# A change to a kernel

A Trainium2 kernel in raw Bass. Each change is traced through the code before it is run; then its result is given, and at the end why.

## The inputs

From the reference program:

~~~python
D_MODEL = 1024
BATCH = 1
SEQ = 512
DEPTH = 1
DEC_BATCH = 1
DEC_SEQ = 1024
PAST_LEN = 128
HEAD_DIM = 64
N_Q_A = 8
N_KV_A = 2
GROUP_A = N_Q_A // N_KV_A
N_HEADS_B = 8
WIDTH_A = N_Q_A * HEAD_DIM
WIDTH_B = N_HEADS_B * HEAD_DIM
MIX_WIDTH = WIDTH_A + WIDTH_B
KV_WIDTH_A = N_KV_A * HEAD_DIM
IN_PROJ_WIDTH = WIDTH_A + 2 * KV_WIDTH_A + 3 * WIDTH_B
Q_BLOCK = 128
GRID_W = 64
ROPE_AXIS_DIM = HEAD_DIM // 2
ROPE_THETA = 10000.0
NA_KH = 8
NA_KW = 16
D_FF = 2816
CONV_W = 3
PLE_DIM = 256
EPS = 1e-6
kernel_name = "hymba_gqa_natten_convffn_ple_encoder"
_drawn_inputs = setup_inputs
def setup_inputs(seed: int = 0) -> dict:
    key = jax.random.key(seed)
    ks = jax.random.split(key, 24)
    f32 = jnp.float32
    def nrm(k, shape, scale):
        return jax.random.normal(k, shape, f32) * scale
    def gain(k, shape):
        return 1.0 + 0.05 * jax.random.normal(k, shape, f32)
    return {
        "x_prompt": nrm(ks[0], (BATCH, SEQ, D_MODEL), 1.0),
        "x_sample": nrm(ks[1], (DEC_BATCH, DEC_SEQ, D_MODEL), 1.0),
        "p_prompt": nrm(ks[2], (DEPTH, BATCH, SEQ, PLE_DIM), 1.0),
        "p_sample": nrm(ks[3], (DEPTH, DEC_BATCH, DEC_SEQ, PLE_DIM), 1.0),
        "attn_norm": gain(ks[4], (DEPTH, D_MODEL)),
        "w_in": nrm(ks[5], (DEPTH, D_MODEL, IN_PROJ_WIDTH), D_MODEL ** -0.5),
        "q_norm_a": gain(ks[6], (DEPTH, HEAD_DIM)),
        "k_norm_a": gain(ks[7], (DEPTH, HEAD_DIM)),
        "rpb_b": nrm(ks[8], (DEPTH, N_HEADS_B, 2 * NA_KH - 1, 2 * NA_KW - 1), 0.1),
        "out_norm_a": gain(ks[9], (DEPTH, WIDTH_A)),
        "out_norm_b": gain(ks[10], (DEPTH, WIDTH_B)),
        "w_out": nrm(ks[11], (DEPTH, MIX_WIDTH, D_MODEL), MIX_WIDTH ** -0.5),
        "ffn_norm": gain(ks[12], (DEPTH, D_MODEL)),
        "w_up": nrm(ks[13], (DEPTH, D_MODEL, 2 * D_FF), D_MODEL ** -0.5),
        "conv_w": nrm(ks[14], (DEPTH, CONV_W, 2 * D_FF), CONV_W ** -0.5),
        "conv_b": nrm(ks[15], (DEPTH, 2 * D_FF), 0.02),
        "w_down": nrm(ks[16], (DEPTH, D_FF, D_MODEL), D_FF ** -0.5),
        "ple_norm": gain(ks[17], (DEPTH, D_MODEL)),
        "w_ple_gate": nrm(ks[18], (DEPTH, D_MODEL, D_MODEL), D_MODEL ** -0.5),
        "w_ple": nrm(ks[19], (DEPTH, PLE_DIM, D_MODEL), PLE_DIM ** -0.5),
        "final_norm": gain(ks[20], (D_MODEL,)),
    }
def setup_inputs(seed=0):
    import zlib
    import numpy as np
    out = dict(_drawn_inputs(seed))
    spreads = {}
    factors = {'conv_b': 4.965, 'ple_norm': 21.724}
    for name, (base, spread) in spreads.items():
        noise = np.random.default_rng([zlib.crc32(name.encode()), seed]).standard_normal(out[name].shape)
        drawn = base * np.exp(spread * noise) if base else spread * noise
        out[name] = __import__('jax').numpy.asarray(drawn.astype(out[name].dtype))
    for name, factor in factors.items():
        out[name] = (out[name] * factor).astype(out[name].dtype)
    return out
~~~

## The kernel

This version passes the check below. Parts that the changes do not touch are left out, as marked.

~~~python
from contextlib import ExitStack
import numpy as np
import concourse.bass as bass
from concourse import mybir
F32 = mybir.dt.float32
F32R = mybir.dt.float32r
ALU = mybir.AluOpType
ACT = mybir.ActivationFunctionType
AXX = mybir.AxisListType.X
P = 128
D = 1024
KT = D // P
TP, TS = 512, 1024
T = TP + TS
GT = 512
G = T // GT
DH = 64
NPAIR_A, NPAIR_B = 4, 4
# ... lines 19 to 23 left out
GRID = 64
NA_KH, NA_KW = 8, 16
RPB_R, RPB_C = 2 * NA_KH - 1, 2 * NA_KW - 1
NEG = 2.0 ** 100
QSCALE = 1.0 / np.sqrt(DH)
N_IN = 18
# ... lines 30 to 38 left out
NA_TILES = 5
ITEMS = 24
# ... lines 41 to 44 left out
NA_ROWS, NA_COLS, VROWS = 8, 16, 4
NA_WIDE = P // VROWS
NA_LEFT = [min(max(NA_COLS * t - NA_KW // 2, 0), GRID - NA_WIDE) for t in range(GRID // NA_COLS)]
BLOCK_KEYS = VROWS * GRID
VBLOCKS = T // BLOCK_KEYS
KEY_BLOCKS = [(0, 2), (2, 3), (3, 3)]
TAB_BLOCK0 = [1, 1, 0]
TAB_ROWS, TAB_COLS = 4 * VROWS, NA_WIDE + NA_COLS
RPB_PADDED = (NA_ROWS + TAB_ROWS - 1, NA_COLS + TAB_COLS - 1)
# ... lines 54 to 56 left out
    _, g, t, _ = item(m)
    if kind == "A":
        return (0, TP) if g == 0 else (TP, TS)
    block, n = KEY_BLOCKS[g]
# ... lines 61 to 63 left out
V_FIRST = ITEMS - 1
def build(nc, a):
    ctx = ExitStack()
    with ctx:
        def sem(name):
            return ctx.enter_context(nc.semaphore(name))
        base = ((nc.sbuf_base + 31) // 32) * 32
        KB = 1024
# ... lines 72 to 85 left out
        tok_std = c("tok_std", [24])
        tok_r = c("tok_r", [24])
# ... lines 88 to 91 left out
        ident = c("ident", [P])
# ... lines 93 to 100 left out
        NH = c("NH", [KT, T], F32R)
        NL = c("NL", [KT, T], F32R)
        WH = c("WH", [2, D], F32R)
        WL = c("WL", [2, D], F32R)
        raw = c("raw", [2, D])
# ... lines 106 to 108 left out
        H = c("H", [KT, T])
        X0 = c.at
        END = nc.sbuf_usable_end
        def over(name, t, shape, dt=F32R, plus=0):
            return nc.alloc_sbuf_tensor_at(name, [P] + list(shape), dt, offset=t + plus)
# ... lines 114 to 133 left out
        obh = c("obh", [T], F32R)
# ... lines 135 to 140 stand in the diff
        QA0, KHA0, KLA0 = (c(name, [T]) for name in ("QA0", "KHA0", "KLA0"))
# ... lines 142 to 145 left out
        VA = [nc.alloc_sbuf_tensor_at(f"VA{s}", [P, T // P, DH], F32, offset=value_home + 3 * KB * s) for s in range(2)]
        c = Region(value_home + 12 * KB)
        probs_home = c.at
# ... lines 149 to 155 stand in the diff
        PR = c("PR", [2, 3 * P])
# ... lines 157 to 160 left out
        vraw = c("vraw", [T])
# ... lines 162 to 172 left out
        to = c("to", [2, 2, GT])
# ... lines 174 to 181 left out
        AH = c("AH", [4, GT], F32R)
# ... lines 183 to 188 left out
        RING = [RB[:, 0], RB[:, 1], RB[:, 2], RB[:, 3], EX[:, 2], EX[:, 3]]
# ... lines 190 to 204 left out
        ps = ctx.enter_context(nc.psum_tensor("ps", [P, 8, GT], F32))
        def flat(t):
            return t.rearrange("p a b -> p (a b)")
        def at_least(eng, s, v):
            if not isinstance(v, int) or v > 0:
                eng.wait_ge(s, v)
        def cols(g, n=GT):
            return slice(g * n, (g + 1) * n)
        c_ld = sem("c_ld")
        w_ld = [sem("w_ld0"), sem("w_ld1")]
        w_sc = sem("w_sc")
        w_hi = sem("w_hi")
        w_lo = sem("w_lo")
        w_done = sem("w_done")
# ... lines 219 to 227 left out
        def load_weight(sp, n, slot, wait=True, row=None):
# ... lines 229 to 241 left out
        def split_hi(act, n, slot, scaled, more=0):
# ... lines 243 to 252 left out
        def three_pass(out, wh, wl, xh, xl, first, last, onto=False):
            nc.tensor.matmul(out, wh, xh, start=first, stop=False, skip_group_check=onto)
            nc.tensor.matmul(out, wh, xl, start=False, stop=False, skip_group_check=onto)
            return nc.tensor.matmul(out, wl, xh, start=False, stop=last, skip_group_check=onto)
        def project(out, slot, g, ks=range(KT), first=True, last=True):
# ... lines 258 to 261 left out
        st_mm, st_std, st_r, st_bc, st_ok = (sem(f"st_{x}") for x in ("mm", "std", "r", "bc", "ok"))
# ... lines 263 to 271 left out
            mm.then_inc(st_mm, 1)
# ... lines 273 to 281 stand in the diff
                pe.wait_ge(st_ok, free)
            for j in range(4):
                col = tok_r[:, 4 * b + j:4 * b + j + 1].to_broadcast([P, P])
                mm = nc.tensor.transpose(ps[:, bank, cols(j, P)], col, ident[:, :])
            mm.then_inc(st_bc, 1)
# ... lines 287 to 290 left out
        x_sq, x_acc, x_hi, x_lo = (sem(f"x_{x}") for x in ("sq", "acc", "hi", "lo"))
        p_rdy = sem("p_rdy")
        a_ev, b_ev = sem("a_ev"), sem("b_ev")
        q_sq, q_low, q_mean, q_std, q_rec, q_n, q_part, q_fin, blk_ok = (
            sem(f"q_{x}") for x in ("sq", "low", "mean", "std", "rec", "n", "part", "fin", "blk"))
        q_cos = sem("q_cos")
# ... lines 297 to 312 stand in the diff
                 ("ones_half", ones_half), ("final_g", final_g), ("convw", convw), ("convb", convb)]
        def group_ready(eng, n, g):
            if g == 2:
                eng.wait_ge(w_done, n + 1)
            elif isinstance(n, int) and n < 2:
                eng.wait_ge(p_rdy, 2 * g + n + 1)
# ... lines 319 to 325 left out
        def first_part_ready(eng, by_part, whole, n, k):
            if k == KT - 1:
                eng.wait_ge(whole, n + 1)
            else:
                eng.wait_ge(by_part, 2 * k + n + 1)
        POOLED = KT - 2
        def s1_sync(sp):
            def load_x(g, k):
                at_least(sp, x_lo, KT * (g - 1) + k + 1)
                at_least(sp, x_sq, KT * (g - 1) + k + 1)
# ... lines 336 to 345 left out
            def store_plain(i, slot):
                row = ROW[i, slot]
                if PART[i, slot] == "v":
                    sp.wait_ge(HALF_EV[slot], 3 * (i + 1))
                    nc.sync.dma_start(a["qkv"][row], (ob if slot else oa)[:]).then_inc(HALF_ST[slot], 16)
                else:
# ... lines 352 to 358 stand in the diff
                    if is_key:
                        nc.sync.dma_start(a["qkl"][row], low[:].bitcast(F32)).then_inc(HALF_ST[slot], 16)
            def store_head(i):
# ... lines 362 to 372 stand in the diff
                    store_head(i - 1)
                store_plain(i, 1)
                if i == 2:
                    sp.wait_ge(x_sq, KT * G)
                    sp.wait_ge(x_acc, (POOLED - 1) * G)
                    nc.sync.dma_start(mask_in[:], a["in_na_mask"]).then_inc(mk_ld, 16)
# ... lines 379 to 381 left out
                if i == NA_TILES + 1:
                    sp.wait_ge(mk_st, 16)
                    sp.wait_ge(st_h, 32 * NA_TILES)
                    sp.wait_ge(q_mean, 3 * NA_TILES)
                    sp.wait_ge(q_fin, 3 * NA_TILES)
                    sp.wait_ge(x_lo, KT * G)
# ... lines 388 to 394 stand in the diff
            pool.sem_inc(w_sc, 2)
# ... lines 396 to 423 left out
        def s1_tensor(pe):
            SUMBANK, ROWBANK = 6, 7
            def sums(g):
                pe.wait_ge(x_acc, (POOLED - 1) * (g + 1))
                pe.wait_ge(x_sq, KT * (g + 1))
                for j in range(4):
                    out = ps[:, SUMBANK, j:j + 1]
                    nc.tensor.matmul(out, accx[:, g % 2, cols(j, P)], ones_d[:, 0:1], start=True, stop=False)
                    nc.tensor.matmul(out, sq_direct[g][:, 0, cols(j, P)], ones_d[:, 0:1], start=False, stop=False)
# ... lines 433 to 439 stand in the diff
            def main(i, g, second):
                n = i * 2 + second
                if g == 0:
                    pe.wait_ge(w_lo, n + 1)
                at_least(pe, b_ev if second else a_ev, (i - 1) * 3 + g + 1)
                signal_group(project(ps[:, 3 * second + g, :], second, g), g)
# ... lines 446 to 450 left out
            def first_body():
# ... lines 452 to 476 left out
                mm.then_inc(w_done, 1)
                sums(2)
# ... lines 479 to 484 stand in the diff
                main(i, 1, 0)
                mean(i - 1, 1)
                main(i, 2, 0)
# ... lines 488 to 490 left out
                main(i, 2, 1)
            first_body()
            body(1)
# ... lines 494 to 503 stand in the diff
                nc.scalar.dma_start(raw[:, n, :], a["w"][n]).then_inc(w_ld[n], 16)
            for name, t in SMALL:
                nc.scalar.dma_start(plain_view(t), a[name]).then_inc(c_ld, 16)
            act.wait_ge(begun, 1)
            nc.scalar.activation(warm[:], warm[:], ACT.Copy).then_inc(begun, 1)
# ... lines 509 to 541 left out
            def high_plain(i, slot):
# ... lines 543 to 545 left out
                for g in range(G):
                    act.wait_ge(HALF_EV[slot], 3 * i + g + 1)
                    nc.scalar.activation((obh if slot else oah)[:, cols(g)], (ob if slot else oa)[:, cols(g)], ACT.Copy,
                                         scale=-QSCALE if PART[i, slot] == "q" else 1.0).then_inc(HALF_HI[slot], 1)
            def high_head(i):
                at_least(act, st_h, 32 * i)
                for g in range(G):
# ... lines 553 to 558 stand in the diff
                    act.wait_ge(x_lo, KT * G)
                    act.wait_ge(x_acc, (POOLED - 1) * G)
                if i <= NA_TILES:
                    square(i - 1, 0)
                    square(i - 1, 1)
                    std(i - 1, 0)
# ... lines 565 to 576 stand in the diff
                    nc.scalar.activation(mask_r[:], mask_in[:], ACT.Copy).then_inc(mk_hi, 1)
            x_split(0)
            x_split(1)
            act.wait_ge(c_ld, 16 * len(SMALL))
# ... lines 581 to 587 left out
            row(1)
            rms_std(act, 3, 4, 6)
# ... lines 590 to 597 stand in the diff
            def x_low(g):
                for k in range(KT):
                    dve.wait_ge(x_hi, KT * g + k + 1)
                    nc.vector.tensor_tensor(NL[:, k, cols(g)], xst[:, k, :], NH[:, k, cols(g)].bitcast(F32),
                                            ALU.subtract).then_inc(x_lo, 1)
                    if g == 0:
                        for n in range(2):
                            first_part_ready(dve, k_hi, w_hi, n, k)
                            part = cols(k, P)
# ... lines 607 to 650 left out
            def out_plain(i, g, slot):
# ... lines 652 to 655 left out
                dst = (ob if slot else oa)[:, cols(g)]
                r = rstd[:, cols(g)]
                if PART[i, slot] == "q":
                    dst = dst.rearrange("p (t r c) -> p r t c", r=NA_ROWS, c=NA_COLS)
                    bank, r = (x.rearrange("p (r t c) -> p r t c", r=NA_ROWS, c=NA_COLS) for x in (bank, r))
                elif ROW[i, slot] > NA_TILES:
# ... lines 662 to 667 stand in the diff
                split_lo(dve, i * 2 + 1, 1)
# ... lines 669 to 677 left out
                if head:
# ... lines 679 to 685 stand in the diff
                        low_plain(i, 0, g)
                if head:
# ... lines 688 to 693 stand in the diff
# ... lines 694 to 699 left out
# ... lines 700 to 713 stand in the diff
            dve.wait_ge(st_ok, 3)
# ... lines 715 to 732 stand in the diff
        FIRST_BLOCK = [sum(UNIT_BLOCKS[:b]) for b in range(6)]
        POOL_ADDS = [n - 1 if n == TP // P else n - 3 for n in UNIT_BLOCKS]
        FIRST_SUM = [sum(POOL_ADDS[:b]) for b in range(6)]
# ... lines 736 to 745 left out
        def every_unit(eng, phase, squares):
# ... lines 747 to 756 left out
            p = NPAIR_A - 1
# ... lines 758 to 766 stand in the diff
            return flat(ps[:, 2 * (m % 2):2 * (m % 2) + 2, :])[:, 0:w]
# ... lines 768 to 773 left out
        def places(w):
            b0, b1 = split_blocks(w)
            return sorted((kb, kn, n) for n, (kb, kn) in enumerate(b0 + b1))
        def fills(kind, p, name):
# ... lines 778 to 785 stand in the diff
            return p * 96 + 96 if kind == "A" else (p - NPAIR_A) * 32 + 48
        def load_piece(kind, name, row, s, dst, done):
            if kind == "B":
                nc.sync.dma_start(dst, piece(name, row, s)).then_inc(done, 16)
                return
            for half in range(2):
                src = a[name][bass.ds(row, 1), cols(2 * half + s, DH // 2), :].rearrange("a p n -> p (a n)")
# ... lines 793 to 807 left out
        def load_keys(kind, i, s):
            row = QROW[kind](i)[1]
            if kind == "B":
                load_both(i, 1, s, KH["B"][s][:], k_ld["B"][s])
            else:
                for half in range(2):
                    load_piece(kind, "qkh", row, s, KH[kind][s][cols(half, DH), :], k_ld[kind][s])
            load_piece(kind, "qkl", row, s, KL[kind][s][0:DH, :], k_ld[kind][s])
# ... lines 816 to 824 stand in the diff
            return t[:, (m // 2) % 2, n0 * b:n0 * b + n, cols(m % 2, P)]
        def turned_src(b, n):
            return ps[:, TBANK + b, 0:n * P].rearrange("p (a c) -> p a c", c=P)
        def turned_dst_b(m, w):
# ... lines 829 to 836 stand in the diff
# ... lines 837 to 839 left out
# ... lines 840 to 852 stand in the diff
                    step(kind, p, i, m, before, after)
            steps("B", NPAIR_A, 0, range(LAP), "A", "B")
            with eng.Fori(0, NPAIR_B - 1) as i:
                steps("B", i + NPAIR_A, i, range(LAP, ITEMS), "B", "B")
                steps("B", i + (NPAIR_A + 1), i + 1, range(LAP), "B", "B")
            steps("B", NPAIR - 1, NPAIR_B - 1, range(LAP, ITEMS), "B", None)
# ... lines 859 to 861 left out
        def s2_sync(sp):
            def load_table(i, s):
# ... lines 864 to 866 left out
                row = RPB_PADDED[1]
                for r in range(NA_ROWS):
                    src = bass.AP(tensor=a["rpb_tensor"], offset=(i * 2 + s) * (RPB_PADDED[0] * row) + row * r,
                                  ap=[[1, NA_COLS], [row, TAB_ROWS], [1, TAB_COLS]])
                    nc.sync.dma_start(TR[cols(r, NA_COLS), :, :], src).then_inc(t_ld[s], 16)
            def scored(p, s):
# ... lines 873 to 887 stand in the diff
            load_masks(0)
            load_table(0, 0)
            with sp.Fori(1, NPAIR_A) as i:
                for s in range(2):
                    scored_a(i - 1, s)
# ... lines 893 to 906 stand in the diff
                    load_queries("B", i, s)
# ... lines 908 to 915 stand in the diff
            pool.wait_ge(k_ld["A"][0], keys_landed("A", 0))
            nc.gpsimd.memset(KL["A"][0][DH:DH + 1, :], 1.0).then_inc(zeroed, 1)
        def s2_pool(pool):
# ... lines 919 to 924 stand in the diff
                pool.wait_ge(t_ld[s], (i + 1) * (16 * NA_ROWS))
                if not isinstance(i, int) or i:
                    pool.wait_ge(m_done, i * ITEMS + ((NPAIR_A - 1) * ITEMS + 12 * (s + 1)))
# ... lines 928 to 968 left out
        def s2_tensor(pe):
            def values(kind, p, s):
                pe.wait_ge(v_ld["A"], 16)
                for b in range(2):
                    pe.wait_ge(t_free[b], fills(kind, p, ("V", s)) - 1 + T_FREE)
                    pe.sem_inc(pe_passed, 1)
                    for j in range(6):
# ... lines 976 to 990 stand in the diff
# ... lines 991 to 994 left out
                left = NA_LEFT[t] * VROWS
# ... lines 996 to 998 left out
                nc.tensor.matmul(out, QS["B"][s][:, at:at + P].bitcast(F32R), keys(KH["B"][s]), start=True, stop=False)
                nc.tensor.matmul(out, Q2[s][:, at:at + P].bitcast(F32R), keys(KL["B"][s]), start=False, stop=True).then_inc(s_rdy, 1)
# ... lines 1001 to 1010 left out
                    mm = nc.tensor.matmul(ps[:, 2 * (t % 2) + c0 // GT, :], q, KH["A"][s][:, k0 + c0:k0 + c0 + GT].bitcast(F32R),
                                          start=True, stop=True)
# ... lines 1013 to 1022 left out
                nc.tensor.matmul(ps[:, 4 + kb % 2, :], KH["A"][s][:, k:k + P].bitcast(F32R), QS["A"][s][:, cols(g)].bitcast(F32R),
                                 start=True, stop=False)
# ... lines 1025 to 1029 left out
                nc.tensor.matmul(ps[:, 4 + kb % 2, :], KL["A"][s][0:DH + 1, k:k + P].bitcast(F32R), Q2A[s][0:DH + 1, cols(g)].bitcast(F32R),
                                 start=False, stop=True).then_inc(st_rdy, 1)
# ... lines 1032 to 1071 left out
                        nc.tensor.matmul(bank[cols(half, DH), 0:HALF_Q], VA[s][:, window("A", 4 * b)[0] // P + kb, :],
                                         PT[:, b % 2, kb, cols(half, HALF_Q)], start=kb == 0, stop=kb == n - 1)
# ... lines 1074 to 1082 left out
            def norm_row(kind, p, b):
# ... lines 1084 to 1088 left out
                mm.then_inc(r_rdy, 1)
            def weigh_both(p, b, m, before):
                s = b // 3
# ... lines 1092 to 1098 stand in the diff
                for kb, kn in key_blocks(w):
# ... lines 1100 to 1109 left out
            def step(kind, p, i, m, before, after):
# ... lines 1111 to 1124 left out
                if m % 4 == 0 and m:
# ... lines 1126 to 1137 stand in the diff
            values("A", 0, 1)
            max_rows(0, 0)
            pe.wait_ge(zeroed, 1)
# ... lines 1141 to 1156 stand in the diff
                nc.scalar.activation(probs(m, w), SC[:, m % 2, 0:w], ACT.Exp, bias=nmax[:, m:m + 1], scale=-1.0,
                                     accum_out=rsum[:, m:m + 1]).then_inc(e_done, 1)
            def turned(kind, p, m, b):
                _, w = window(kind, m)
                act.wait_ge(t_rdy[b], fills(kind, p, ("T", m)))
# ... lines 1162 to 1180 left out
            def step(kind, p, i, m, before, after):
# ... lines 1182 to 1193 left out
                if after is None and m in (6, 10):
                    n = OUT0 + m // 10
# ... lines 1196 to 1202 stand in the diff
                    spread_copy(p - 1, 5)
# ... lines 1204 to 1215 left out
            def square(p, g):
                act.wait_ge(o_done, p * 6 + (3 + g + 1 + O_FREE))
                act.wait_ge(o_acc, p * G + g + ACC_FREE_O)
                src = H[:, bass.ds(p, 1), cols(g)].rearrange("p a n -> p (a n)")
                nc.scalar.activation(sqo[:], src, ACT.Square).then_inc(o_sq, 1)
# ... lines 1221 to 1223 left out
            stage_left(act, 0)
# ... lines 1225 to 1239 stand in the diff
                if kind == "A":
# ... lines 1241 to 1305 left out
            def step(kind, p, i, m, before, after):
# ... lines 1307 to 1328 left out
                    out("A", p - 1, 5)
# ... lines 1330 to 1336 stand in the diff
            values(0, 0)
# ... lines 1338 to 1657 left out
        PRODUCTS = [("a", A11, "p_lo", 6, True, False), ("a", A21, "p_lo", 7, True, False), ("a", A22, "p_hi", 7, False, True),
# ... lines 1659 to 1734 left out
        def z_evicted(eng, idx, second=True):
# ... lines 1736 to 2659 left out
        block = ctx.enter_context(nc.Block())
# ... lines 2661 to 2728 left out
def layout(x):
# ... lines 2730 to 2738 left out
# ... lines 2739 to 2745 stand in the diff
    tiles += [tile(w_out[rows], P * m + k) for m in range(KT)]
# ... lines 2747 to 2769 left out
def program(nc, arrays):
# ... lines 2771 to 2776 left out
    a["qkv"] = nc.dram_tensor("qkv", (N_IN, P, T), F32, kind="Internal").ap()
# ... lines 2778 to 2783 stand in the diff
    a["in_na_mask"] = a["na_mask"]
    a["na_mask"] = nc.dram_tensor("na_mask_r", (P, T), F32, kind="Internal").ap()
# ... lines 2786 to 2796 left out
~~~

## The check

Each version is built for the chip and then run in the instruction-level simulator with its race detector on. The run must end, and the outputs must be finite and agree with the reference within bounds. A version can fail by a data race, a semaphore race, a deadlock, NaN or inf, wrong values, a read of memory that it has not written, or a refusal by the build. The simulator fills memory that was never written with NaN and refuses most reads of bytes that still belong to an earlier tile. The race detector takes semaphore waits and drains, with what follows from them, as order. Queue order serves between TensorE's matmuls and transposes, except in the row-tile case below; on another engine it does not order a compute instruction's write after an earlier compute instruction's read, whatever the distance. It also counts as data races, when nothing orders them, two engines on one PSUM bank and 32-partition quadrant, reads included; two matmuls from different row tiles of one tiling mode into one bank and quadrant; and two Pool instructions in which different Q7 cores both read or both write the same 16 partitions, the cores being counted from each operand's start partition. A wait on an engine's compute instruction covers its earlier compute instructions. Most reads of SBUF or PSUM bytes last written under another tensor's name are refused, padding included.

## Change 1, to the kernel above

~~~diff
--- before.py
+++ after.py
@@ -135,6 +135,8 @@
         sq_direct = [over("sqd0", X0, [2, GT], F32, 12 * KB), over("sqd1", X0, [2, GT], F32, 16 * KB), over("sqd2", X0, [2, GT], F32, 20 * KB)]
         qs = c("qs", [G, GT])
         qsh = nc.alloc_sbuf_tensor_at("qsh", [P, 2, GT], F32R, offset=c.at)
+        VWH, VWL = over("VWH", X0, [2, D], F32R, 6 * KB), over("VWL", X0, [2, D], F32R, 26 * KB)
+        value_out = over("value_out", X0, [6, 2 * P], F32, 14 * KB)
         accx = c("accx", [2, GT])
         assert c.at <= END
         c = Region(late)
@@ -149,7 +151,7 @@
         PT = nc.alloc_sbuf_tensor_at("PT", [P, 2, TS // P, GT], F32, offset=probs_home)
         c = Region(probs_home + 16 * KB)
         PF = nc.alloc_sbuf_tensor_at("PF", [P, 2, 3, 2 * P], F32, offset=probs_home)
-        VF = [nc.alloc_sbuf_tensor_at(f"VF{n}", [P, len(NA_LEFT), P], F32, offset=probs_home + (6 + 2 * n + 2 * (n > 2)) * KB) for n in range(VBLOCKS)]
+        VF = [nc.alloc_sbuf_tensor_at(f"VF{n}", [P, len(NA_LEFT), P], F32, offset=X0 + 2 * n * KB if n < 3 else probs_home + 2 * n * KB) for n in range(VBLOCKS)]
         lows_home = c.at
         c = Region(lows_home + 16 * KB)
         key_sum, key_part = c("key_sum", [2, GT]), c("key_part", [GT])
@@ -273,9 +275,9 @@
         def rms_std(act, call, n, bank):
             act.wait_ge(st_mm, call)
             nc.scalar.activation(tok_std[:, 0:n], ps[:, bank, 0:n], ACT.Sqrt, bias=eps[:, 0:1]).then_inc(st_std, 1)
-        def rms_recip(dve, call, n):
+        def rms_recip(dve, call, n, at=0):
             dve.wait_ge(st_std, call)
-            nc.vector.reciprocal(tok_r[:, 0:n], tok_std[:, 0:n]).then_inc(st_r, 1)
+            nc.vector.reciprocal(tok_r[:, at:at + n], tok_std[:, 0:n]).then_inc(st_r, 1)
         def rms_spread(pe, call, b, number, bank, free=None):
             pe.wait_ge(st_r, call)
             if free is not None:
@@ -297,16 +299,27 @@
         st_a, st_b, st_h = sem("st_a"), sem("st_b"), sem("st_h")
         a_hi, b_hi, h_hi, a_lo, b_lo, h_lo = (sem(x) for x in ("a_hi", "b_hi", "h_hi", "a_lo", "b_lo", "h_lo"))
         t_ldc = sem("t_ldc")
-        BODIES = N_IN // 2
-        PART = {(i, slot): "vqk"[(row - NA_TILES) % 3]
-                for i in range(BODIES) for slot, row in ((0, 2 * i), (1, NA_TILES + i if i < NA_TILES else 2 * i + 1))
+        BODIES, VALUE_BODY = N_IN // 2, N_IN // 2 - 2
+        PART = {(i, slot): "v" if row == NA_TILES else "kq"[(row - NA_TILES) % 2]
+                for i in range(VALUE_BODY) for slot, row in ((0, 2 * i), (1, NA_TILES + i if i < NA_TILES else 2 * i + 1))
                 if slot or i >= NA_TILES}
+        TOKEN_TILES, VALUE_BUFS = T // P, 6
+        VALUES = 2 * TOKEN_TILES
         ROW = {(i, slot): (2 * i + slot if i >= NA_TILES else NA_TILES + i) for i, slot in PART}
         HALF_EV, HALF_HI, HALF_LO, HALF_ST = (a_ev, b_ev), (a_hi, b_hi), (a_lo, b_lo), (st_a, st_b)
         def splits_before(i, slot):
             return sum(PART[x] != "v" for x in PART if x[1] == slot and x[0] < i)
         def stores_before(i, slot):
             return sum({"v": 16, "q": 64, "k": 80}[PART[x]] for x in PART if x[1] == slot and x[0] < i)
+        vt_rdy, vt_out, vt_st = sem("vt_rdy"), sem("vt_out"), sem("vt_st")
+        def value_done(eng, x):
+            i, t = divmod(x, TOKEN_TILES)
+            if t == TOKEN_TILES - 1:
+                eng.wait_ge(w_done, 2 * (VALUE_BODY + i) + 2)
+            else:
+                eng.wait_ge(vt_rdy, (TOKEN_TILES - 1) * i + t + 1)
+        def value_weights(i):
+            return (WH, WL) if i > VALUE_BODY else (VWH, VWL)
         g_ld, begun, k_hi, k_lo, mk_ld, mk_hi, mk_st = (sem(x) for x in ("g_ld", "begun", "k_hi", "k_lo", "mk_ld", "mk_hi", "mk_st"))
         SMALL = [("eps", eps), ("ones_d", ones_d), ("ident", ident)]
         LATER = [("blk", blk), ("qk_g", qk_g), ("rope_c", rope_c), ("rope_s", rope_s),
@@ -352,7 +365,7 @@
                     sp.wait_ge(HALF_LO[slot], 3 * splits_before(i + 1, slot))
                     high, low = (obh, obl) if slot else (oah, oal)
                     is_key = PART[i, slot] == "k"
-                    n = (row - NA_TILES - 1) // 3 * 2 + is_key
+                    n = row - NA_TILES - 1
                     for s in range(2):
                         for half, t in enumerate((high, high if is_key else low)):
                             nc.sync.dma_start(a["heads"][n, s, cols(half, DH)], t[cols(s, DH), :].bitcast(F32)).then_inc(HALF_ST[slot], 16)
@@ -362,11 +375,22 @@
                 sp.wait_ge(h_lo, 3 * (i + 1))
                 nc.sync.dma_start(a["qkh"][i], oqh[:].bitcast(F32)).then_inc(st_h, 16)
                 nc.sync.dma_start(a["qkl"][i], oql[:].bitcast(F32)).then_inc(st_h, 16)
+            def store_values(x):
+                i, t = divmod(x, TOKEN_TILES)
+                sp.wait_ge(vt_out, x + 1)
+                for r in range(P // GRID):
+                    row = t // 2 * BLOCK_KEYS + t % 2 * (P // GRID) + r
+                    dst = bass.AP(tensor=a["values_tensor"], offset=(2 * i * T + row) * P, ap=[[VROWS * P, GRID], [T * P, 2], [1, P]])
+                    nc.sync.dma_start(dst, value_out[cols(r, GRID), x % VALUE_BUFS, :].rearrange("p (a n) -> p a n", a=2)).then_inc(vt_st, 16)
             store_plain(0, 1)
             for i in range(1, BODIES):
                 if i < BODIES - 1:
                     load_weight(sp, i * 2 + 2, 0)
                     load_weight(sp, i * 2 + 3, 1)
+                if i >= VALUE_BODY:
+                    for x in range(TOKEN_TILES):
+                        store_values((i - VALUE_BODY) * TOKEN_TILES + x)
+                    continue
                 if i >= NA_TILES:
                     store_plain(i, 0)
                 if i <= NA_TILES:
@@ -388,7 +412,7 @@
                     sp.wait_ge(x_acc, (POOLED - 1) * G)
                     load_queries("A", 0, 0)
                     load_keys("A", 0, 0)
-                    load_values("A", 0)
+                    load_values()
             sp.wait_ge(t_ldc, 16 * len(LATER))
         def s1_pool(pool):
             nc.gpsimd.memset(warm[:], 0.0).then_inc(begun, 1)
@@ -433,7 +457,7 @@
                     mm = nc.tensor.matmul(out, sq_direct[g][:, 1, cols(j, P)], ones_d[:, 0:1], start=False, stop=True)
                 mm.then_inc(st_mm, 1)
             def spread(g):
-                rms_spread(pe, g + 1, 0, g + 1, ROWBANK, g if g else None)
+                rms_spread(pe, g + 1, g, g + 1, ROWBANK, g if g else None)
             def slice_of(n, g, k):
                 return three_pass(ps[:, 3 * n + g, :], WH[:, n, cols(k, P)], WL[:, n, cols(k, P)],
                                   NH[:, k, cols(g)], NL[:, k, cols(g)], k == 0, k == KT - 1)
@@ -479,6 +503,22 @@
                 spread(2)
                 pe.wait_ge(st_ok, G)
                 pe.wait_ge(blk_ok, 1)
+            def value_tile(x):
+                i, t = divmod(x, TOKEN_TILES)
+                if t == 0:
+                    pe.wait_ge(w_lo, 2 * (VALUE_BODY + i) + 2)
+                if x < VALUE_BUFS:
+                    pe.wait_ge(b_ev if x >= G else a_ev, 3 * (VALUE_BODY - 1) + x % G + 1)
+                else:
+                    pe.wait_ge(vt_out, x - VALUE_BUFS + 1)
+                wh, wl = value_weights(VALUE_BODY + i)
+                out = ps[:, x % VALUE_BUFS, 0:2 * P].rearrange("p (a n) -> p a n", a=2)
+                for k in range(KT):
+                    mm = three_pass(out, NH[:, k, cols(t, P)], NL[:, k, cols(t, P)], wh[:, :, cols(k, P)], wl[:, :, cols(k, P)], k == 0, k == KT - 1)
+                if t == TOKEN_TILES - 1:
+                    mm.then_inc(w_done, 2)
+                else:
+                    mm.then_inc(vt_rdy, 1)
             def body(i):
                 main(i, 0, 0)
                 mean(i - 1, 0)
@@ -494,10 +534,11 @@
             with pe.Fori(2, NA_TILES) as i:
                 body(i)
             body(NA_TILES)
-            with pe.Fori(NA_TILES + 1, BODIES) as i:
-                for second in range(2):
-                    for g in range(G):
-                        main(i, g, second)
+            for second in range(2):
+                for g in range(G):
+                    main(VALUE_BODY - 1, g, second)
+            for x in range(VALUES):
+                value_tile(x)
         def s1_scalar(act):
             nc.scalar.dma_start(flat(gains[:]), a["gains"]).then_inc(g_ld, 16)
             for n in range(2):
@@ -553,6 +594,21 @@
                     act.wait_ge(q_fin, 3 * i + g + 1)
                     nc.scalar.activation(oqh[:, cols(g)], oq[:, cols(g)], ACT.Copy,
                                          scale=-QSCALE if i < NA_TILES - 1 else 1.0).then_inc(h_hi, 1)
+            def value_hi(n):
+                act.wait_ge(w_sc, n + 1)
+                if n < 2 * VALUE_BODY + 2:
+                    act.wait_ge(q_fin, 3 * NA_TILES)
+                else:
+                    act.wait_ge(w_done, n - 3)
+                wh, _ = value_weights(n // 2)
+                nc.scalar.activation(wh[:, n % 2, :], raw[:, n % 2, :], ACT.Copy).then_inc(w_hi, 1)
+            def value_scaled(x):
+                if x == 0:
+                    act.wait_ge(st_r, G)
+                value_done(act, x)
+                at_least(act, vt_st, 32 * (x - VALUE_BUFS + 1))
+                t = x % TOKEN_TILES
+                nc.scalar.activation(value_out[:, x % VALUE_BUFS, :], ps[:, x % VALUE_BUFS, 0:2 * P], ACT.Copy, scale=tok_r[:, t:t + 1]).then_inc(vt_out, 1)
             def body(i):
                 split_hi(act, i * 2 + 1, 1, i * 2 + 2)
                 if i == 1:
@@ -565,12 +621,16 @@
                     square(i - 1, 2)
                     std(i - 1, 1)
                     std(i - 1, 2)
-                if i < BODIES - 1:
+                if i == VALUE_BODY - 1:
+                    value_hi(2 * VALUE_BODY)
+                else:
                     split_hi(act, i * 2 + 2, 0, i * 2 + 3)
                 if i >= NA_TILES:
                     high_plain(i, 0)
                 if i <= NA_TILES:
                     high_head(i - 1)
+                if i == VALUE_BODY - 1:
+                    value_hi(2 * VALUE_BODY + 1)
                 high_plain(i, 1)
                 if i == 3:
                     act.wait_ge(mk_ld, 16)
@@ -590,8 +650,12 @@
             row(2)
             act.wait_ge(t_ldc, 16 * len(LATER))
             nc.scalar.activation(blk_r[:], blk[:], ACT.Copy).then_inc(blk_ok, 1)
-            for i in range(1, BODIES):
+            for i in range(1, VALUE_BODY):
                 body(i)
+            for x in range(VALUES):
+                value_scaled(x)
+                if x in (1, 3):
+                    value_hi(2 * VALUE_BODY + 2 + x // 2)
             act.wait_ge(begun, 2)
             nc.scalar.activation(warm[:], warm[:], ACT.Exp).then_inc(begun, 1)
         def s1_vector(dve):
@@ -662,6 +726,10 @@
                     dst = dst.rearrange("p (b c r) -> p b r c", c=GRID, r=VROWS)
                     bank, r = (x.rearrange("p (b r c) -> p b r c", r=VROWS, c=GRID) for x in (bank, r))
                 nc.vector.tensor_tensor(dst, bank, r, ALU.mult).then_inc(HALF_EV[slot], 1)
+            def value_lo(n):
+                dve.wait_ge(w_hi, n + 1)
+                wh, wl = value_weights(n // 2)
+                nc.vector.tensor_tensor(wl[:, n % 2, :], raw[:, n % 2, :], wh[:, n % 2, :].bitcast(F32), ALU.subtract).then_inc(w_lo, 1)
             def body(i):
                 head = i <= NA_TILES
                 first = out_plain if i >= NA_TILES else (lambda i, g, _: out_a(i, g))
@@ -679,7 +747,9 @@
                     rotary(i - 1, 0)
                     head_norm(i - 1, 2)
                 first(i, 2, 0)
-                if i < BODIES - 1:
+                if i == VALUE_BODY - 1:
+                    value_lo(2 * VALUE_BODY)
+                else:
                     split_lo(dve, i * 2 + 2, 0)
                 if i >= NA_TILES:
                     for g in range(G):
@@ -688,6 +758,8 @@
                     rotary(i - 1, 1)
                     low_head(i - 1, 0)
                 out_plain(i, 0, 1)
+                if i == VALUE_BODY - 1:
+                    value_lo(2 * VALUE_BODY + 1)
                 if head:
                     rotary(i - 1, 2)
                     low_head(i - 1, 1)
@@ -700,14 +772,14 @@
                 low_plain(i, 1, 2)
             x_low(0)
             x_low(1)
-            rms_recip(dve, 1, 4)
+            rms_recip(dve, 1, 4, 0)
             x_low(2)
-            rms_recip(dve, 2, 4)
+            rms_recip(dve, 2, 4, 4)
             dve.wait_ge(st_ok, 1)
             out_a(0, 0)
             out_plain(0, 0, 1)
             split_lo(dve, 2, 0)
-            rms_recip(dve, 3, 4)
+            rms_recip(dve, 3, 4, 8)
             dve.wait_ge(st_ok, 2)
             out_a(0, 1)
             out_plain(0, 1, 1)
@@ -715,18 +787,21 @@
             dve.wait_ge(t_ldc, 16 * len(LATER))
             out_a(0, 2)
             out_plain(0, 2, 1)
-            for i in range(1, BODIES):
+            for i in range(1, VALUE_BODY):
                 body(i)
+            for slot in range(2):
+                value_lo(2 * VALUE_BODY + 2 + slot)
         t_ld, tab = ([sem(f"{x}{s}") for s in range(2)] for x in ("t_ld", "tab"))
         q_ld, k_ld = ({kind: [sem(f"{x}{kind}{s}") for s in range(2)] for kind in "AB"} for x in ("q_ld", "k_ld"))
-        v_ld = {kind: sem(f"v_ld{kind}") for kind in "AB"}
+        v_ld = {"A": sem("v_ldA")}
+        vf_ld, VF_BASE = [mk_ld, g_ld, t_ldc], [16, 16, 16 * len(LATER)]
         all_stored = sem("all_stored")
         zeroed, pe_passed, dve_passed, sp_passed = (sem(x) for x in ("zeroed", "pe_passed", "dve_passed", "sp_passed"))
         s_rdy, m_done, e_done = sem("s_rdy"), sem("m_done"), sem("e_done")
         t_rdy, t_free = ([sem(f"{x}{b}") for b in range(2)] for x in ("t_rdy", "t_free"))
-        ri_ok, r_rdy, pv_done, o_copy, o_sum, o_done, o_sq, o_acc, v_rdy, v_free = (
-            sem(x) for x in ("ri_ok", "r_rdy", "pv_done", "o_copy", "o_sum", "o_done", "o_sq", "o_acc", "v_rdy", "v_free"))
-        T_FREE = ACC_FREE_O = V_FREE = 1
+        ri_ok, r_rdy, pv_done, o_copy, o_sum, o_done, o_sq, o_acc = (
+            sem(x) for x in ("ri_ok", "r_rdy", "pv_done", "o_copy", "o_sum", "o_done", "o_sq", "o_acc"))
+        T_FREE = ACC_FREE_O = 1
         O_FREE = E_FREE = 2
         st_rdy, a_exp, row_t, row_ok, p_sum, d_sum = (sem(x) for x in ("st_rdy", "a_exp", "row_t", "row_ok", "p_sum", "d_sum"))
         UNIT_BLOCKS = [TP // P, TS // P, TS // P] * 2
@@ -758,9 +833,9 @@
             for b in range(2, 6):
                 phase(p, b, (p, b - 1), (p, b + 1) if b < 5 else None)
                 squares(p, b)
-        TBANK, PVBANK, RBANK, VBANK = 4, 6, 7, 3
+        TBANK, PVBANK, RBANK = 4, 6, 7
         PVBANK_B = (6, 2)
-        QROW = {"A": lambda i: (i, 4, 5), "B": lambda i: (i * 3 + 6, i * 3 + 7, i * 3 + 8)}
+        QROW = {"A": lambda i: (i, 4, 5), "B": lambda i: (i * 2 + 6, i * 2 + 7)}
         def probs(m, w):
             return PR[:, m % 2, 0:w]
         def score_bank(m, w):
@@ -778,8 +853,9 @@
             if kind == "A":
                 return name[1] + 1
             return (p - NPAIR_A) * (ITEMS // 2) + (2 + name[1] // 2 + 1)
-        def value_fills(p, block):
-            return (p - NPAIR_A) * VBLOCKS + block
+        VALUES_OF = [0, 0, 1, 1, 1, 2]
+        def values_landed(p, g):
+            return (p - NPAIR_A) * (32 * VALUES_OF.count(g)) + (32 * VALUES_OF.count(g) + VF_BASE[g])
         def keys_landed(kind, p):
             return 96 if kind == "A" else (p - NPAIR_A) * 32 + 48
         def queries_landed(kind, p):
@@ -816,9 +892,13 @@
         def load_masks(s):
             nc.sync.dma_start(Q2[s][DH:P, :], a["na_mask"][0:DH]).then_inc(q_ld["B"][s], 16)
             nc.sync.dma_start(KL["B"][s][DH:P, :], a["na_mask"][DH:P]).then_inc(k_ld["B"][s], 16)
-        def load_values(kind, i):
-            row = QROW[kind](i)[2]
-            nc.sync.dma_start(vraw[:], a["qkv"][bass.ds(row, 1)].rearrange("a p n -> p (a n)")).then_inc(v_ld[kind], 16)
+        def load_values():
+            nc.sync.dma_start(vraw[:], a["qkv"][NA_TILES]).then_inc(v_ld["A"], 16)
+        def load_block(i, n):
+            for half in range(2):
+                at = n * BLOCK_KEYS + NA_LEFT[2 * half] * VROWS
+                src = bass.AP(tensor=a["values_tensor"], offset=i * (T * P) + at * P, ap=[[P, P], [NA_LEFT[1] * VROWS * P, 2], [1, P]])
+                nc.sync.dma_start(VF[n][:, 2 * half:2 * half + 2, :], src).then_inc(vf_ld[VALUES_OF[n]], 16)
         def turned_dst(t, m, w, b):
             n0 = len(split_blocks(w)[0])
             n = len(split_blocks(w)[b])
@@ -829,8 +909,6 @@
             return PF[:, (m // 2) % 2, 0:len(key_blocks(w)), cols(m % 2, P)]
         def value_src(b):
             return ps[:, TBANK + b, 0:6 * DH].rearrange("p (a c) -> p a c", c=DH)
-        def value_part(block):
-            return flat(VF[block][:]), ps[:, VBANK, :]
         def read_out(kind, p, m, before, middle):
             if m == 2 and before == "B" and not middle:
                 return p - 1, 5
@@ -840,13 +918,6 @@
         FIRST_ORDER = [2, 0, 1, 3, 4, 5, 6, 7]
         oh_hi, oh_lo = sem("oh_hi"), sem("oh_lo")
         LAP = 4
-        VALUE_BLOCK = {0: 1, 2: 2, 3: 3, 5: 4, 8: 5}
-        def new_values(kind, p, m, after, values_b, mine=range(VBLOCKS)):
-            block = VALUE_BLOCK.get(m)
-            if kind == "B" and block in mine:
-                values_b(p, block)
-            if m == V_FIRST and after == "B" and 0 in mine:
-                values_b(p + 1, 0)
         def every_pair(eng, step):
             def steps(kind, p, i, ms, before, after):
                 for m in ms:
@@ -873,15 +944,21 @@
                 sp.wait_ge(s_rdy, p * ITEMS + 12 * (s + 1))
             def scored_a(p, s):
                 sp.wait_ge(st_rdy, p * sum(UNIT_BLOCKS) + sum(UNIT_BLOCKS[:3]) * (s + 1))
+            def weighed(i, b):
+                sp.wait_ge(pv_done, i * 6 + ((NPAIR_A - 1) * 6 + b))
+                sp.sem_inc(sp_passed, 1)
             load_keys("A", 0, 1)
             load_queries("A", 0, 1)
             load_weight(sp, OUT0, 0)
             load_weight(sp, OUT0 + 1, 1)
-            sp.wait_ge(st_a, stores_before(BODIES, 0))
-            sp.wait_ge(st_b, stores_before(BODIES, 1))
+            sp.wait_ge(st_a, stores_before(VALUE_BODY, 0))
+            sp.wait_ge(st_b, stores_before(VALUE_BODY, 1))
+            sp.wait_ge(vt_st, 32 * VALUES)
             sp.sem_inc(all_stored, 1)
-            sp.wait_ge(t_rdy[1], fills("A", 0, ("V", 1)))
-            load_values("B", 0)
+            for half in range(2):
+                sp.wait_ge(t_rdy[half], fills("A", 0, ("V", 1)))
+            for n in range(3):
+                load_block(0, n)
             load_queries("B", 0, 0)
             load_keys("B", 0, 0)
             sp.wait_ge(mk_st, 16)
@@ -893,14 +970,14 @@
                     load_queries("A", i, s)
             load_table(0, 1)
             scored_a(NPAIR_A - 1, 1)
+            sp.wait_ge(pv_done, NPAIR_A * 6 - 1)
+            for n in range(3, VBLOCKS):
+                load_block(0, n)
             load_queries("B", 0, 1)
             load_keys("B", 0, 1)
             load_masks(1)
             with sp.Fori(1, NPAIR_B) as i:
                 load_table(i, 0)
-                sp.wait_ge(v_rdy, value_fills(i + (NPAIR_A - 1), VBLOCKS))
-                sp.sem_inc(sp_passed, 1)
-                load_values("B", i)
                 for s in range(2):
                     scored(i + (NPAIR_A - 1), s)
                     sp.sem_inc(sp_passed, 1)
@@ -908,8 +985,16 @@
                     load_keys("B", i, s)
                     if s == 0:
                         load_table(i, 1)
+                        weighed(i, 4)
+                        load_block(i, 0)
+                        load_block(i, 1)
+                weighed(i, 5)
+                load_block(i, 2)
+                weighed(i, 6)
+                for n in range(3, VBLOCKS):
+                    load_block(i, n)
         def s2_presets(pool):
-            for s, count in ((o_done, O_FREE), (o_acc, ACC_FREE_O), (t_free[0], T_FREE), (t_free[1], T_FREE), (v_free, V_FREE),
+            for s, count in ((o_done, O_FREE), (o_acc, ACC_FREE_O), (t_free[0], T_FREE), (t_free[1], T_FREE),
                              (a_exp, E_FREE), (e_done, NPAIR_A * ITEMS), (r_rdy, NPAIR_A * 6), (o_copy, NPAIR_A * 6)):
                 pool.sem_inc(s, count)
             pool.wait_ge(w_sc, OUT0)
@@ -919,6 +1004,8 @@
             for n, (v, value) in enumerate(((blk[:], 1.0), (KL["A"][1][DH:DH + 1, :], 1.0), (neg1[:], -1.0),
                                             (acc_o[0][:], 0.0), (acc_o[1][:], 0.0)), 1):
                 pool.wait_ge(zeroed, n)
+                if n == 5:
+                    pool.wait_ge(vt_st, 32 * VALUES)
                 nc.gpsimd.memset(v, value).then_inc(zeroed, 1)
             pool.wait_ge(zeroed, 6)
             def table(i, s):
@@ -976,15 +1063,6 @@
                         mm = nc.tensor.transpose(ps[:, TBANK + b, cols(j, DH)], vraw[cols(s, DH), cols(6 * b + j, P)],
                                                  ident[cols(s, DH), cols(s, DH)])
                     mm.then_inc(t_rdy[b], 1)
-            def values_b(p, block):
-                if block == 0:
-                    pe.wait_ge(v_ld["B"], (p - NPAIR_A) * 16 + 16)
-                pe.wait_ge(v_free, value_fills(p, block) + V_FREE)
-                pe.sem_inc(pe_passed, 1)
-                for j, left in enumerate(NA_LEFT):
-                    at = block * BLOCK_KEYS + left * VROWS
-                    mm = nc.tensor.transpose(ps[:, VBANK, cols(j, P)], vraw[:, at:at + P], ident[:, :])
-                mm.then_inc(v_rdy, 1)
             def scores_b(p, m):
                 s, g, t, _ = item(m)
                 block, w = window("B", m)
@@ -1092,7 +1170,7 @@
                 for half in range(2):
                     pe.wait_ge(t_free[half], fills("B", p, ("T", m + half)) + T_FREE)
                 if m < 12 and m % 4 == 0:
-                    pe.wait_ge(v_free, value_fills(p, sum(KEY_BLOCKS[m // 4])) + V_FREE)
+                    pe.wait_ge(vf_ld[m // 4], values_landed(p, m // 4))
                 if m % 4 == 0:
                     pe.wait_ge(o_done, p * 6 + b - 1 + O_FREE)
                 first, w = window("B", m)
@@ -1126,12 +1204,10 @@
                     norm_row(kind, p, m // 4 - 1)
                 if m == 0 and before == "B":
                     norm_row(before, p - 1, 5)
-                if i is not None:
-                    new_values(kind, p, m, after, values_b)
-            pe.wait_ge(a_ev, 3 * BODIES)
+            pe.wait_ge(vt_out, VALUES - 3)
             max_pass(0, 0, 0)
             max_pass(0, 0, 1)
-            pe.wait_ge(b_ev, 3 * BODIES)
+            pe.wait_ge(vt_out, VALUES)
             values("A", 0, 0)
             max_pass(0, 0, 2)
             max_pass(0, 0, 3)
@@ -1141,16 +1217,11 @@
             for b in range(2):
                 pe.wait_ge(t_free[b], 2 + T_FREE)
             every_unit(pe, phase, lambda p, b: None)
-            values_b(NPAIR_A, 0)
             every_pair(pe, step)
         def s2_scalar(act):
             def values(p, s):
                 act.wait_ge(t_rdy[0], fills("A", p, ("V", s)))
                 nc.scalar.activation(VA[s][:, 0:6, :], value_src(0), ACT.Copy).then_inc(t_free[0], 1)
-            def values_b(p, block):
-                act.wait_ge(v_rdy, value_fills(p, block) + 1)
-                dst, src = value_part(block)
-                nc.scalar.activation(dst, src, ACT.Copy).then_inc(v_free, 1)
             def exps(kind, p, m):
                 _, w = window(kind, m)
                 act.wait_ge(m_done, p * ITEMS + m + 1)
@@ -1196,7 +1267,6 @@
                     split_hi(act, n, n % 2, n + 1)
                 if after is None and m in (15, 17):
                     ahead_hi(m == 17)
-                new_values(kind, p, m, after, values_b, (0, 2, 4))
                 if m % 4 == 0 and m:
                     spread_copy(p, m // 4 - 1)
                 if m == 0 and before == "B":
@@ -1225,15 +1295,11 @@
             every_unit(act, phase, squares)
             for m in range(2):
                 exps("B", NPAIR_A, m)
-            values_b(NPAIR_A, 0)
             every_pair(act, step)
         def s2_vector(dve):
             def values(p, s):
                 dve.wait_ge(t_rdy[1], fills("A", p, ("V", s)))
                 nc.vector.tensor_copy(VA[s][:, 6:12, :], value_src(1)).then_inc(t_free[1], 1)
-            def values_b(p, block):
-                dve.wait_ge(v_rdy, value_fills(p, block) + 1)
-                nc.vector.tensor_copy(*value_part(block)).then_inc(v_free, 1)
             def row_max(kind, p, m):
                 s, g, t, _ = item(m)
                 _, w = window(kind, m)
@@ -1330,7 +1396,6 @@
                 if i is not None:
                     if m % 4 == 2:
                         inverse(p, m // 4)
-                    new_values(kind, p, m, after, values_b, (1, 3, 5))
             row_max("A", 0, 0)
             row_max("A", 0, 1)
             row_max("A", 0, 2)
@@ -2739,7 +2804,7 @@
     k = np.arange(P)
     head = [pair[:P], pair[P:2 * P], pair[2 * P:3 * P], pair[3 * P:], 512 + k]
     head = [q[ROTARY] for q in head]
-    plain = [640 + k] + [768 + 512 * part + P * i + k for i in range(4) for part in range(3)]
+    plain = [640 + k] + [768 + 512 * part + P * i + k for i in range(4) for part in range(2)] + [1792 + P * i + k for i in range(4)]
     order = [y for two in zip(head, plain[:NA_TILES]) for y in two] + plain[NA_TILES:]
     rows = np.concatenate([pair, 512 + np.arange(512)])
     tiles = [tile(w_in, q) for q in order]
@@ -2778,6 +2843,7 @@
     for name in ("qkh", "qkl"):
         a[name] = nc.dram_tensor(name, (N_IN, P, T), F32, kind="Internal").ap()
     a["heads"] = nc.dram_tensor("heads", ((N_IN - NA_TILES - 1) // 3 * 2, 2, P, T), F32, kind="Internal").ap()
+    a["values_tensor"] = nc.dram_tensor("values", (NPAIR_B, T, P), F32, kind="Internal")
     a["hT"] = nc.dram_tensor("hT", (KT, P, T), F32, kind="Internal").ap()
     a["act"] = nc.dram_tensor("act", (NJ, P, T), F32, kind="Internal").ap()
     a["act_t"] = nc.dram_tensor("act_t", (4, NJ // 2, P, GT), F32, kind="Internal").ap()
~~~

### Trace

1. The diff, in order.
 - Overlays at X0: VWH 6–14 KB, VWL 26–34 KB, value_out 14–20 KB. VF[0..2] move to X0+0..6 KB and VF[3..5] to probs_home+6..12 KB.
 - `rms_recip` and `rms_spread` take a token offset, so tok_r keeps 12 columns.
 - Constants: VALUE_BODY = 7, PART becomes v, q, k, q, k..., and semaphores vt_rdy, vt_out and vt_st are new.
 - SP: `heads` index, `store_values`, `load_values()`.
 - PE: `value_tile` on banks 0..5. ACT: `value_hi`, `value_scaled`. DVE: `value_lo`.
 - Stage 2: `v_ld["B"]`, `v_rdy`, `v_free` and the B value transposes go. `load_block` DMAs count on mk_ld, g_ld and t_ldc, and `weighed` gates them.
 - Pool: a vt_st wait before the fifth memset. Host: tile order. DRAM: `values_tensor` (4, T, P).

2. Row order. The host gives row 5 = 640+k, rows 6..13 = q0,k0,q1,k1,..., and rows 14..17 = v0..v3. PART gives row 5 "v", row 6 `"kq"[1]` = q, row 7 k, up to row 13 k. `n = row - NA_TILES - 1` runs 0..7, and `heads` has 12 // 3 * 2 = 8 entries. QROW B gives (2i+6, 2i+7). All agree.

3. Projection shapes. `three_pass(out, NH[...], NL[...], wh[:, :, cols(k, P)], wl...)` has 128 tokens as stationary columns and 2×128 features moving. The output is [128, 256] fp32, half a bank. The products are NH·wh, NH·wl and NL·wh, as before with the roles exchanged. One start and one stop per bank group close this.

4. Token scale. `rms_recip(dve, 1, 4, 0)`, `(2, 4, 4)` and `(3, 4, 8)` put token tile t in column t. `rms_spread(pe, g + 1, g, ...)` reads 4g+j, the same columns. ACT waits `st_r` ≥ 3 before x = 0, and scale=tok_r[:, t:t+1] is a per-token scalar on partitions. Correct.

5. Weight chain. `value_hi(14)` needs w_sc 15, and SP loads tile 14 in body 6. DVE then gives w_lo 15 by `value_lo(14)` and 16 by `value_lo(15)`. PE x = 0 waits w_lo ≥ 16. Is there a cycle? ACT issues `value_hi(14)`, `high_plain(6, 0)`, `value_hi(15)`, and DVE issues `out_plain(6, 2, 0)` before `value_lo(14)`, so neither waits on a later item. Tiles 16 and 17 go to WH after w_done ≥ 13 and 14, the last uses of slots 0 and 1. PE x = 12 waits w_lo ≥ 18, given after ACT x = 1 and x = 3. No cycle.

6. w_done. Body 6 leaves 14. x = 11 and x = 23 add 2 each, giving 16 and 18, which `value_done` expects: 2*(7+i)+2. vt_rdy reaches 11 and 22. The Trainium skill names 1 as the compute increment. Whether the builder takes 2 on a matmul is not shown by a printed line, so this stays a small risk.

7. PSUM. x = 0..5 wait a_ev or b_ev at 19..21, the evictions of body 6 from the same banks. x = 6 waits vt_out ≥ 1, and x = 23 waits ≥ 18. In stage 2, vt_out ≥ 21 covers x up to 20, whose banks are 0, 1 and 2. The first two 512-wide max passes use banks 0 and 2. Then vt_out ≥ 24 frees the rest. Clean.

8. DRAM layout. `store_values`: row = t//2*256 + t%2*2 + r, stepping 4 rows per grid column, so key index = 4c + row within the block. `load_block`: NA_LEFT = 0, 8, 24, 32, both halves stepping 8, and the last window ends at 1280+128+128 = 1536. The bounds hold and the key order matches. `vt_st` ≥ 32*24 = 768 precedes the loads, which is every increment.

9. VF reloads. Counts: blocks 0,1 → 64 on mk_ld, blocks 2,3,4 → 96 on g_ld, block 5 → 32 on t_ldc, each plus its base. For pair p, `values_landed` equals everything issued so far on that semaphore, because the next pair's blocks wait `weighed` 4, 5 or 6. Unit 3 last reads blocks 0,1, unit 4 block 2, unit 5 blocks 3..5. The waits are for full totals. For VF[3..5], pv_done ≥ 23 covers PE's reads of PT[:, 0] in unit 4. Whether DVE and Pool sums of that half are also covered lies in lines left out.

10. Overlays at X0. VWH starts where VF[2] ends. value_out ends at 20 KB, inside the squares read by `sums`, which st_r ≥ 3 follows. The neighbours of VWL and the place of acc_o are in left-out lines, so nothing is concluded.

11. The value_out ring. ACT writes slot x % 6 after `at_least(act, vt_st, 32 * (x - VALUE_BUFS + 1))`. SP sends two DMAs per x, `.then_inc(vt_st, 16)` each, after only `sp.wait_ge(vt_out, x + 1)`. At x = 6 the wait is vt_st ≥ 32. By then ACT has finished x = 0..5, so SP may have issued all 12 DMAs, worth 192 on vt_st. Can other increments than x = 0's two meet 32?

12. Nothing in `store_values` waits on vt_st, so stores 1..5 are not held behind store 0. The Trainium skill's DMA page says completion is not FIFO per issuing engine, and that with DMAs in flight sharing one semaphore, a wait for part of the total can pass before the earliest has landed. The two DMAs of x = 1 could supply the 32 while slot 0 is still being read. Does another wait close it? The PE gate for x = 6 is vt_out ≥ 1, ACT's own increment, and vt_rdy comes from PE. Neither speaks of the store. x = 7 (64) and on to x = 23 (576) have the same form.

13. Are the other DMA waits of this shape? `st_h` at 32*i has only i tiles' stores issued, since the next need h_hi. k_ld B at 48 is a total, and the block loads are split over three semaphores with full totals. vt_st in the ACT loop is the one that waits for part of what may be in flight.

14. Weighing. Layout, weights, banks and block reloads close. The vt_st wait inside `value_scaled` is ambiguous from x = 6 on: different DMA increments can meet it, and the overwrite of value_out[:, 0] is then unordered with the store. The ambiguous semaphore wait is met first, in stage 1, before any stage 2 doubt. The forecast is a semaphore race. A pass would need stores from one queue to count as finishing in order.

Verdict before the run: it fails with a semaphore race (chance of passing: 27 in 100).

### Result

The version failed with a semaphore race.

~~~text
SemaphoreRace: Activation (I-9407) waits for semaphore $151 vt_st >= 32, which can be met by SP (I-357) (incremented it to 16), SP (I-358) (incremented it to 32) and also by SP (I-363) (incremented it to 80), SP (I-364) (incremented it to 96): on hardware the wait may pass after either.
~~~

## Trying a fix

Steps 11 and 12 found it: Activation's `vt_st >= 32` at x = 6 is meant for store 0 (I-357, I-358, to 16 and 32), while store 2 (I-363, I-364, to 80 and 96) may supply it. Each store must follow the full count of earlier ones; this needs no new semaphore.

~~~diff
--- before.py
+++ after.py
@@ -379,4 +379,5 @@
                 i, t = divmod(x, TOKEN_TILES)
                 sp.wait_ge(vt_out, x + 1)
+                at_least(sp, vt_st, 32 * x)
                 for r in range(P // GRID):
                     row = t // 2 * BLOCK_KEYS + t % 2 * (P // GRID) + r
~~~

Store x is now issued only once stores 0 to x - 1 have given all 32 * x, so every increment beyond the count of Activation's wait is ordered after the increments it counts. SP waits only for DMAs already issued, so no cycle arises. The main risk is a hidden stage 2 fault: `pv_done` at 23 may not cover the DVE and Pool sums of PT[:, 0] before the loads into VF[3..5], and the neighbours of the X0 overlays are left out. Chance of passing: 62 in 100.

The patched version passed the check.

The pass confirms that one line closes the race and that the forecast's VF[3..5] doubt brought no report; the patched version was not run on a chip. The wait adds more order than needed, since a store's two DMAs now overlap with no other store's. The cause's "Each store must follow the full count of earlier ones" is too strong: separate semaphores for parts of the ring, each waited on for a full total, could also serve. No other printed place needs the same mend.

## Why change 1 failed

A wait for at least a count shows that particular stores have landed only if every increment it does not count is ordered after the wait, or after the increments it does count. The Trainium skill's DMA page gives the hardware side: completion is not FIFO per issuing engine. A chip could therefore overwrite slot 0 while it is still being stored (not run). Nothing protected these lines before the change, because the `value_out` ring is new with it.

The trace in hindsight. Steps 11 and 12 decided it, and they hold. Step 12 offered the stores of x = 1 as the other source, while the message names those of x = 2; the mechanism is the same. The patched version settles, for the simulator, the doubt in step 6 about `mm.then_inc(w_done, 2)` and the one in step 9 about the loads into VF[3..5], since both stand unchanged in it. Steps 9 and 10 left points to omitted lines and concluded nothing from them.

To carry over. When a change adds a ring of buffers stored by DMA, check, for each reuse wait, that every increment it does not count is ordered after the wait or after the increments it counts. A running count such as 32 per store does not show that the oldest one has landed when later stores may be issued without waiting for it.
